# A change to a kernel

A Trainium2 kernel in Tile. Each change is traced through the code before it is run; then its result is given, and at the end why.

## The inputs

From the reference program:

~~~python
D_MODEL = 1024
BATCH = 1
SEQ = 512
DEPTH = 1
DEC_BATCH = 1
DEC_SEQ = 2048
PAST_LEN = 128
N_HEADS = 8
QK_NOPE = 64
QK_ROPE = 32
V_DIM = 64
Q_RANK = 256
KV_RANK = 128
ATTN_W = N_HEADS * V_DIM
Q_BLOCK = 128
ROPE_THETA = 10000.0
SSM_W = D_MODEL // 2
SSM_GROUP = 16
SSM_GROUPS = SSM_W // SSM_GROUP
SSM_STATE = 64
N_DIR = 2
DT_MIN = 1e-3
DT_MAX = 1e-1
IN_W = Q_RANK + KV_RANK + QK_ROPE + SSM_W
MIX_W = ATTN_W + SSM_W
D_FF = 4 * D_MODEL
EPS = 1e-6
kernel_name = "hymba_s5_mla_encoder"
_first_inputs = setup_inputs
_narrow_inputs = setup_inputs
~~~

The reference program's inputs, by name, type and shape:

~~~text
x_prompt: float32 [1, 512, 1024]
x_sample: float32 [1, 2048, 1024]
norm1_g: float32 [1, 1024]
w_in: float32 [1, 1024, 928]
q_norm_g: float32 [1, 256]
w_uq: float32 [1, 256, 768]
kv_norm_g: float32 [1, 128]
w_ukv: float32 [1, 128, 1024]
lam_re: float32 [1, 2, 32, 64]
lam_im: float32 [1, 2, 32, 64]
log_dt: float32 [1, 2, 32]
b_re: float32 [1, 2, 32, 64, 16]
b_im: float32 [1, 2, 32, 64, 16]
c_re: float32 [1, 2, 32, 16, 64]
c_im: float32 [1, 2, 32, 16, 64]
d_skip: float32 [1, 512]
w_glu: float32 [1, 512, 512]
b_glu: float32 [1, 512]
attn_out_g: float32 [1, 512]
ssm_out_g: float32 [1, 512]
w_out: float32 [1, 1024, 1024]
norm2_g: float32 [1, 1024]
w_mlp1: float32 [1, 1024, 4096]
w_mlp2: float32 [1, 4096, 1024]
final_g: float32 [1024]
~~~

## The kernel

This version passes the check below. Parts that the changes do not touch are left out, as marked.

~~~python
from contextlib import ExitStack
import numpy as np
import concourse.bass as bass
import concourse.tile as tile
from concourse import mybir
F32 = mybir.dt.float32
F32R = mybir.dt.float32r
AF = mybir.ActivationFunctionType
ALU = mybir.AluOpType
AX = mybir.AxisListType
PSUM = bass.MemoryType.PSUM
D = 1024
TP, TS = 512, 2048
T = TP + TS
NB = T // 512
H = 8
G = 32
EPS = 1e-6
SCALE = 1.0 / float(np.sqrt(96.0))
NJ = 322
FF = 4096
NG = 2
def order(n):
    return np.arange(n).reshape(n // 8, 8).T.reshape(-1)
class Build:
    def __init__(self, tc, ins, outs):
        self.tc, self.nc, self.i, self.o = tc, tc.nc, ins, outs
        self.nrow = 0
    def dma(self, out, in_):
        self.nc.sync.dma_start(out=out, in_=in_)
    def hi(self, out, in_, **kw):
        self.nc.scalar.activation(out, in_, AF.Copy, **kw)
    def lo(self, out, in_, hi, eng=None):
        (eng or self.nc.vector).tensor_tensor(out, in_, hi.bitcast(F32), ALU.subtract)
    def mm3(self, ps, wh, wl, xh, xl, start=True, stop=True):
        mm = self.nc.tensor.matmul
        mm(ps, wh, xh, start=start, stop=False)
        mm(ps, wh, xl, start=False, stop=False)
        mm(ps, wl, xh, start=False, stop=stop)
    def pool(self, es, side, name, bufs, psum=False):
        kw = {"space": PSUM} if psum else {}
        return es.enter_context(self.tc.tile_pool(name=name, bufs=bufs, side=side, **kw))
    def constants(self, pool):
        nc = self.nc
        self.ones = pool.tile([128, 128], F32, name="ones")
        nc.vector.memset(self.ones, 1.0)
        self.ident = pool.tile([128, 128], F32, name="ident")
        self.dma(self.ident, self.i["ident"])
        self.mhalf = pool.tile([128, 1], F32, name="mhalf")
        nc.vector.memset(self.mhalf, -0.5)
        self.gains = pool.tile([128, 36], F32, name="gains")
# ... lines 52 to 55 left out
    def rstd(self, out, sq, dim, ps_pool, sp, ptag="stat", tag="strow"):
        nc = self.nc
        n = sq.shape[-1]
        ps = ps_pool.tile([1, n], F32, tag=ptag, name="stat")
        nc.tensor.matmul(ps, self.ones[:, 0:1], sq, start=True, stop=True)
        row = sp.tile([1, n], F32, tag=tag, name="strow")
        nc.scalar.activation(row, ps, AF.Copy)
        c = sp.tile([128, n // 128], F32, tag="stcol", name="stcol")
        self.dma(c, row)
        nc.vector.tensor_scalar(c, c, 1.0 / dim, EPS, ALU.mult, ALU.add)
        nc.gpsimd.tensor_tensor(c, c, self.mhalf[:, 0:1].to_broadcast([128, n // 128]), ALU.pow)
        self.spread(out, c, n // 128)
    def spread(self, out, c, n):
        d = self.tc.dram_tile([128 * n], F32, name=f"row{self.nrow}")
        self.nrow += 1
        self.dma(d, c)
        self.dma(out, d.unsqueeze(0).to_broadcast([out.shape[0], 128 * n]))
    def load_w(self, pool, raw_pool, name, nk, cols, step):
        wh = pool.tile([128, nk, cols], F32R, name=name + "h")
        wl = pool.tile([128, nk, cols], F32R, name=name + "l")
        for k in range(0, nk, step):
            raw = raw_pool.tile([128, step, cols], F32, tag="wraw", name="wraw")
            self.dma(raw, self.i[name][:, k:k + step])
            self.hi(wh[:, k:k + step], raw)
            self.lo(wl[:, k:k + step], raw, wh[:, k:k + step])
        return wh, wl
    def split_x(self, x, xh, xl, k):
        self.hi(xh[:, k], x, scale=self.g1[:, k:k + 1])
        self.nc.vector.scalar_tensor_tensor(xl[:, k], x, self.g1[:, k:k + 1], xh[:, k].bitcast(F32),
                                            ALU.mult, ALU.subtract)
    def ssum(self, x, n, sp, tag):
        nc = self.nc
        w = x.shape[-1]
        sq = sp.tile([128, n, w], F32, tag=tag, name=tag)
        for k in range(n):
            nc.scalar.activation(sq[:, k], x[:, k], AF.Square)
        m = n
        while m > 1:
            m //= 2
            nc.gpsimd.tensor_tensor(sq[:, 0:m], sq[:, 0:m], sq[:, m:2 * m], ALU.add)
        return sq[:, 0]
    def project_in(self, es, name, tiles, nt, xbufs, hbufs, stats, cost):
        nc = self.nc
        S = "right"
# ... lines 100 to 110 left out
        for t0 in range(0, T, nt):
# ... lines 112 to 114 left out
            if stats:
                x = xr.tile([128, 8, nt], F32, tag="x", name="x")
# ... lines 117 to 119 left out
            else:
                xs = []
                for k in range(0, 8, 2):
                    x = xr.tile([128, 2, nt], F32, tag="x", name="x")
                    self.dma(x, self.i["xT"][:, k:k + 2, t0:t0 + nt])
                    xs += [x[:, 0], x[:, 1]]
            for k in range(8):
                h_ = xp.tile([128, nt], F32R, tag="xh", name="xh")
                l_ = xp.tile([128, nt], F32R, tag="xl", name="xl")
# ... lines 129 to 135 left out
            for c0, mm, store in tiles:
                ps = pm.tile([128, nt], F32, tag="mm", name="mm")
# ... lines 138 to 140 left out
                o = op.tile([128, nt], F32, tag="o", name="o")
# ... lines 142 to 144 left out
    def store_u(self, m):
        def store(t0, o):
            if t0 < TP:
                d = self.uT[m][:, t0 // 64:(t0 + o.shape[1]) // 64, 0:64]
                j = 64
            else:
                d = self.uT[m][:, (t0 - TP) // 256:(t0 - TP + o.shape[1]) // 256, 64:320]
                j = 256
            self.dma(d, o.rearrange("p (t j) -> p t j", j=j))
        return store
    def store_c(self, m, mm):
        def store(t0, o):
            c = t0 % 512
            self.dma(self.cT[t0 // 512][m, 0:mm, c:c + o.shape[1]], o)
        return store
    def phase_qkv(self, es):
        tc, nc = self.tc, self.nc
        S = "right"
# ... lines 163 to 171 left out
        def norm_split(src, n, gains, dim, tag):
            c = sp.tile([128, n, 512], F32, tag="c" + tag, name="c" + tag)
            self.dma(c, src.rearrange("m p t -> p m t"))
            sq = self.ssum(c, n, sp, "sq")
            r = sp.tile([128, 512], F32, tag="r" + tag, name="r" + tag)
            self.rstd(r, sq, dim, pst, sp)
            ch = sp.tile([128, n, 512], F32R, tag="ch" + tag, name="ch" + tag)
            cl = sp.tile([128, n, 512], F32R, tag="cl" + tag, name="cl" + tag)
# ... lines 180 to 184 left out
        def put(ps, store):
            o = op.tile([128, 2, 512], F32R, tag="qk", name="qk")
            self.hi(o[:, 0], ps)
            self.lo(o[:, 1], ps, o[:, 0])
            store(o.bitcast(F32))
        for b in range(NB):
            tok = slice(b * 512, (b + 1) * 512)
            cq_t = sp.tile([128, 512], F32, tag="cos", name="cos")
            sn_t = sp.tile([128, 512], F32, tag="sin", name="sin")
            sk_t = sp.tile([64, 512], F32, tag="sik", name="sik")
# ... lines 195 to 199 left out
            kr = sp.tile([64, 512], F32, tag="kr", name="kr")
            self.dma(kr, self.cT[b][3, 0:64])
            t1 = sp.tile([32, 512], F32, tag="t1", name="t1")
            t2 = sp.tile([32, 512], F32, tag="t2", name="t2")
# ... lines 204 to 206 left out
            ko = op.tile([32, 2, 512], F32R, tag="qk", name="kro")
# ... lines 208 to 211 left out
            for m in range(4):
                ps = pm.tile([128, 512], F32, tag="mm", name="mm")
                self.mm3(ps, kvh[:, 0, cols(m)], kvl[:, 0, cols(m)], ckh[:, 0], ckl[:, 0])
                def store(o, m=m):
                    self.dma(self.Ks[b][2 * m:2 * m + 2], o)
                put(ps, store)
                yield 1.2
            for t in range(4):
                ps = pm.tile([128, 512], F32, tag="mm", name="mm")
                tt = slice(t * 128, (t + 1) * 128)
                self.mm3(ps, ckh[:, 0, tt], ckl[:, 0, tt], kvh[:, 0, 512:], kvl[:, 0, 512:])
                vo = op.tile([128, 8, 2, 64], F32R, tag="qk", name="vo")
# ... lines 224 to 231 left out
            for m in (4, 5, 0, 1, 2, 3):
                ps = pm.tile([128, 512], F32, tag="mm", name="mm")
# ... lines 234 to 236 left out
                    def store(o, m=m):
                        self.dma(self.Qs[b][2 * m:2 * m + 2, 0:64], o)
                    put(ps, store)
                else:
                    c_ = sp.tile([128, 512], F32, tag=f"rc{m}", name=f"rc{m}")
                    s_ = sp.tile([128, 512], F32, tag=f"rs{m}", name=f"rs{m}")
# ... lines 243 to 250 left out
                            def store(o, r_=r_):
                                self.dma(self.Qs[b][:, 64 + 16 * r_:80 + 16 * r_], o)
                            put(c_, store)
                yield 2.0
    def cmul(self, outr, outi, ar, ai, br, bi, t, engs, conj=False):
        e1, e2 = engs
        t1, t2 = t
        e1.tensor_tensor(t1, ar, br, ALU.mult)
        e2.tensor_tensor(t2, ai, bi, ALU.mult)
        e1.tensor_tensor(outr, t1, t2, ALU.add if conj else ALU.subtract)
        e2.tensor_tensor(t1, ai, br, ALU.mult)
        e1.tensor_tensor(t2, ar, bi, ALU.mult)
        e2.tensor_tensor(outi, t1, t2, ALU.subtract if conj else ALU.add)
    def ssm_prep(self, kp, tp):
        nc = self.nc
        V, S = nc.vector, nc.scalar
        def t32(name, pool=tp, n=32):
            return pool.tile([128, n], F32, name=name)
        par = tp.tile([128, 3, 32], F32, name="par")
# ... lines 270 to 273 left out
        dt, zr, zi, er = t32("dt"), t32("zr"), t32("zi"), t32("er")
# ... lines 275 to 289 left out
        S.activation(sn, r, AF.Sin)
        S.activation(cs, r, AF.Sin, scale=0.5)
        V.tensor_tensor(cs, cs, cs, ALU.mult)
        V.tensor_scalar(cs, cs, -2.0, 1.0, ALU.mult, ALU.add)
        P = tp.tile([128, 2, 32, 9], F32, name="P")
        tm = tp.tile([128, 2, 32, 16], F32, name="tm")
        V.memset(P[:, 0, :, 0], 1.0)
        V.memset(P[:, 1, :, 0], 0.0)
        V.tensor_tensor(P[:, 0, :, 1], er, cs, ALU.mult)
        V.tensor_tensor(P[:, 1, :, 1], er, sn, ALU.mult)
        w = 1
        while w < 8:
            bc = lambda c: P[:, c, :, w:w + 1].to_broadcast([128, 32, w])
            sl = slice(1, w + 1)
            dl = slice(w + 1, 2 * w + 1)
            self.cmul(P[:, 0, :, dl], P[:, 1, :, dl], P[:, 0, :, sl], P[:, 1, :, sl], bc(0), bc(1),
                      (tm[:, 0, :, 0:w], tm[:, 1, :, 0:w]), (V, V))
            w *= 2
        e8 = tp.tile([128, 2, 32], F32, name="e8")
        ca, sa = cs, sn
        for s in range(3):
            t1 = t32("sqa")
            dst_c, dst_s = (e8[:, 0], e8[:, 1]) if s == 2 else (t32(f"c{s}"), t32(f"s{s}"))
            V.tensor_tensor(t1, sa, sa, ALU.mult)
            V.tensor_tensor(dst_c, ca, ca, ALU.mult)
# ... lines 315 to 317 left out
        self.r8 = kp.tile([128, 32], F32, name="r8")
        V.tensor_tensor(self.r8, er, er, ALU.mult)
        V.tensor_tensor(self.r8, self.r8, self.r8, ALU.mult)
        V.tensor_tensor(self.r8, self.r8, self.r8, ALU.mult)
        self.pin = kp.tile([128, 2, 32, 8], F32, name="pin")
        pw = tp.tile([128, 2, 32, 8], F32, name="pw")
# ... lines 324 to 327 left out
        self.pout = kp.tile([128, 2, 32, 8], F32, name="pout")
        bc = lambda c: e8[:, c].unsqueeze(2).to_broadcast([128, 32, 8])
        self.cmul(self.pout[:, 0], self.pout[:, 1], pw[:, 0], pw[:, 1], bc(0), bc(1),
                  (tm[:, 0, :, 0:8], tm[:, 1, :, 0:8]), (V, V), conj=True)
        V.tensor_scalar(self.pout[:, 1], self.pout[:, 1], -1.0, None, ALU.mult)
        den, am = t32("den"), t32("am")
        V.tensor_tensor(den, lre, lre, ALU.mult)
        V.tensor_tensor(am, lim, lim, ALU.mult)
        V.tensor_tensor(den, den, am, ALU.add)
        V.reciprocal(den, den)
        V.tensor_scalar(am, P[:, 0, :, 1], -1.0, None, ALU.add)
        bf = tp.tile([128, 2, 32], F32, name="bf")
        self.cmul(bf[:, 0], bf[:, 1], am, P[:, 1, :, 1], lre, lim,
                  (tm[:, 0, :, 0], tm[:, 1, :, 0]), (V, V), conj=True)
        V.tensor_tensor(bf, bf, den.unsqueeze(1).to_broadcast([128, 2, 32]), ALU.mult)
        B = tp.tile([128, 2, 32, 16], F32, name="B")
        self.dma(B, self.i["Bm"])
        self.bb = kp.tile([128, 2, 32, 16], F32, name="bb")
        bc = lambda c: bf[:, c].unsqueeze(2).to_broadcast([128, 32, 16])
        self.cmul(self.bb[:, 0], self.bb[:, 1], B[:, 0], B[:, 1], bc(0), bc(1),
                  (tm[:, 0], tm[:, 1]), (V, V))
        self.C = kp.tile([128, 2, 32, 16], F32, name="C")
        self.dma(self.C, self.i["Cm"])
        self.nCi = kp.tile([128, 32, 16], F32, name="nCi")
        V.tensor_scalar(self.nCi, self.C[:, 1], -1.0, None, ALU.mult)
        self.Dc = kp.tile([16, 32], F32, name="Dc")
        self.dma(self.Dc, self.i["Dm"])
        self.mask = kp.tile([128, 2 * NJ], F32, name="mask")
        self.dma(self.mask, self.i["mask"])
        self.Es = kp.tile([128, 2, 32, 32], F32, name="Es")
        self.Ek = kp.tile([128, 4, 3, 32], F32, name="Ek")
        E, te = self.Es, tp.tile([128, 2, 32, 16], F32, name="te")
        st_ = tp.tile([128, 2, 32], F32, name="step")
        V.tensor_copy(st_[:, 0], e8[:, 0])
        V.tensor_scalar(st_[:, 1], e8[:, 1], sgn[:, 0:1], None, ALU.mult)
        V.memset(E[:, 0, :, 0], 1.0)
        V.memset(E[:, 1, :, 0], 0.0)
        w = 1
        while w < 512:
            if w < 32:
                bc = lambda c: st_[:, c].unsqueeze(2).to_broadcast([128, 32, w])
                self.cmul(E[:, 0, :, w:2 * w], E[:, 1, :, w:2 * w], E[:, 0, :, 0:w], E[:, 1, :, 0:w],
                          bc(0), bc(1), (te[:, 0, :, 0:w], te[:, 1, :, 0:w]), (V, nc.gpsimd))
            else:
                n = {32: 0, 64: 1, 128: 2, 256: 3}[w]
                V.tensor_copy(self.Ek[:, n, 0:2], st_)
                V.tensor_scalar(self.Ek[:, n, 2], st_[:, 1], -1.0, None, ALU.mult)
            t1, nx = t32("sqe"), tp.tile([128, 2, 32], F32, tag="nx", name="nx")
            V.tensor_tensor(t1, st_[:, 1], st_[:, 1], ALU.mult)
# ... lines 377 to 382 left out
    def ssm(self, es):
        tc, nc = self.tc, self.nc
        V, S, GP = nc.vector, nc.scalar, nc.gpsimd
        L = "left"
        bp = self.pool(es, L, "sb", 1)
        wp = self.pool(es, L, "sw", 2)
        gp = self.pool(es, L, "sg", 2)
        ps_s = self.pool(es, L, "sps", 1, True)
        ps_y = self.pool(es, L, "spy", 2, True)
        NU = 2
        Ub = [bp.tile([128, NJ], F32, name=f"U{n}") for n in range(NU)]
        for u in Ub:
            V.memset(u[:, 64:65], 0.0)
            V.memset(u[:, 321:322], 0.0)
        def prep(gb):
            gs = slice(NG * gb, NG * gb + NG)
            shp = [128, NG, 8, 16]
            tm = bp.tile([128, 2, NG, 8, 16], F32, tag="tm", name="tm")
            bh = lambda x: x.unsqueeze(3).to_broadcast(shp)
            bt = lambda x: x.unsqueeze(2).to_broadcast(shp)
            M = bp.tile([128, 2, NG, 8, 16], F32, tag="M", name="M")
            self.cmul(M[:, 0], M[:, 1], bh(self.pin[:, 0, gs]), bh(self.pin[:, 1, gs]),
                      bt(self.bb[:, 0, gs]), bt(self.bb[:, 1, gs]), (tm[:, 0], tm[:, 1]), (GP, GP))
            O = bp.tile([128, 2, NG, 8, 16], F32, tag="O", name="O")
            pr, pi = bh(self.pout[:, 0, gs]), bh(self.pout[:, 1, gs])
            cr, ci, cn = bt(self.C[:, 0, gs]), bt(self.C[:, 1, gs]), bt(self.nCi[:, gs])
            GP.tensor_tensor(tm[:, 0], pr, cr, ALU.mult)
            GP.tensor_tensor(tm[:, 1], pi, ci, ALU.mult)
            GP.tensor_tensor(O[:, 0], tm[:, 0], tm[:, 1], ALU.add)
            GP.tensor_tensor(tm[:, 0], pi, cr, ALU.mult)
            GP.tensor_tensor(tm[:, 1], pr, cn, ALU.mult)
            GP.tensor_tensor(O[:, 1], tm[:, 0], tm[:, 1], ALU.add)
            Of = O.rearrange("p c g t h -> p c g (t h)")
            Oh = wp.tile([128, 2, NG, 128], F32R, tag="Oh", name="Oh")
            Ol = wp.tile([128, 2, NG, 128], F32R, tag="Ol", name="Ol")
            self.hi(Oh, Of)
            self.lo(Ol, Of, Oh, GP)
            Mf = M.rearrange("p c g t h -> p c g (t h)")
            dd = bp.tile([16, NG, 16], F32, tag="dd", name="dd")
            V.tensor_tensor(dd, self.ident[0:16, 0:16].unsqueeze(1).to_broadcast([16, NG, 16]),
                            self.Dc[:, gs].unsqueeze(2).to_broadcast([16, NG, 16]), ALU.mult)
            ws = bp.tile([128, 2, NG, 16], F32, tag="ws", name="ws")
            for d in range(2):
                kw = ps_y.tile([128, NG, 16], F32, tag="y", name="kw")
                ds = slice(64 * d, 64 * d + 64)
                for g in range(NG):
                    gg = NG * gb + g
                    nc.tensor.matmul(kw[:, g], Mf[ds, 0, g], self.C[ds, 0, gg], start=True, stop=False)
                    if d == 1:
                        us = slice(0, 64)
                        nc.tensor.matmul(kw[0:16, g], Mf[us, 0, g, 112:128], self.C[us, 0, gg], start=False, stop=False)
                        nc.tensor.matmul(kw[0:16, g], Mf[us, 1, g, 112:128], self.nCi[us, gg], start=False, stop=False)
                        nc.tensor.matmul(kw[0:16, g], self.ident[0:16, 0:16], dd[:, g], start=False, stop=False)
                    nc.tensor.matmul(kw[:, g], Mf[ds, 1, g], self.nCi[ds, gg], start=False, stop=True)
                V.tensor_copy(ws[:, d], kw)
            W = self.Wd[gb]
            for g in range(NG):
                st0 = W[g].rearrange("k r h -> r k h")
                self.dma(st0[7:15], ws[:, 1, g])
                self.dma(st0[0:7], ws[0:112, 0, g])
            Tr = bp.tile([128, NG, 128], F32, tag="Tr", name="Tr")
            for g in range(NG):
                src = bass.AP(tensor=W.tensor, offset=W.offset + g * 3840,
                              ap=[[16, 8], [240, 16], [1, 128]])
                self.dma(Tr[:, g], src)
            Th = wp.tile([128, NG, 128], F32R, tag="Th", name="Th")
            Tl = wp.tile([128, NG, 128], F32R, tag="Tl", name="Tl")
            self.hi(Th, Tr)
            self.lo(Tl, Tr, Th, GP)
            Mh = wp.tile([128, 2, NG, 128], F32R, tag="Mh", name="Mh")
            Ml = wp.tile([128, 2, NG, 128], F32R, tag="Ml", name="Ml")
            for c in range(2):
                tr = ps_y.tile([128, NG, 128], F32, tag="y", name="tr")
                for g in range(NG):
                    nc.tensor.transpose(tr[:, g], Mf[:, c, g], self.ident)
                self.hi(Mh[:, c], tr)
                self.lo(Ml[:, c], tr, Mh[:, c])
            return Oh, Ol, Th, Tl, Mh, Ml
        for gb in range(G // NG):
            if gb * NG == 16:
                yield "u23"
            Oh, Ol, Th, Tl, Mh, Ml = prep(gb)
            yield 0.0
            for g in range(NG):
                gg = NG * gb + g
                U = Ub[gg % NU]
                m_, g8 = gg // 8, gg % 8
                src = self.uT[m_][16 * g8:16 * g8 + 16].rearrange("h t j -> t h j")
                self.dma(U[:, 0:64], src[:, :, 0:64])
                self.dma(U[:, 65:321], src[:, :, 64:320])
                Uh = gp.tile([128, NJ], F32R, tag="Uh", name="Uh")
                Ul = gp.tile([128, NJ], F32R, tag="Ul", name="Ul")
                self.hi(Uh, U)
                self.lo(Ul, U, Uh, GP)
                E = gp.tile([128, 3, NJ], F32, tag="E", name="E")
                GP.tensor_copy(E[:, 0:2, 0:32], self.Es[:, :, gg])
                te = bp.tile([128, 2, 2, 128], F32, tag="te", name="te")
                for n, w in enumerate((32, 64, 128, 256)):
                    k = min(w, NJ - w)
                    er, ei, en = (self.Ek[:, n, c, gg:gg + 1] for c in range(3))
                    S.activation(te[:, 1, 0, 0:k], E[:, 1, 0:k], AF.Copy, scale=en)
                    S.activation(te[:, 1, 1, 0:k], E[:, 0, 0:k], AF.Copy, scale=ei)
                    S.activation(te[:, 0, :, 0:k], E[:, 0:2, 0:k], AF.Copy, scale=er)
                    GP.tensor_tensor(E[:, 0:2, w:w + k], te[:, 0, :, 0:k], te[:, 1, :, 0:k], ALU.add)
                S.activation(E[:, 2], E[:, 1], AF.Copy, scale=-1.0)
                dec = gp.tile([128, 2 * NJ], F32, tag="dec", name="dec")
                S.activation(dec, self.mask, AF.Copy, scale=self.r8[:, gg:gg + 1])
                Eb = E[:, 0:1].to_broadcast([128, 2, NJ])
                St = ps_s.tile([128, 2, 512], F32, tag="S", name="S")
                for c in range(2):
                    self.mm3(St[:, c, 0:NJ], Mh[:, c, g], Ml[:, c, g], Uh, Ul)
                Sv = St[:, :, 0:NJ]
                r1 = gp.tile([128, 2, NJ], F32, tag="r1", name="r1")
                V.tensor_tensor(r1, Sv, Eb, ALU.mult)
                V.tensor_tensor(Sv, Sv, E[:, 2:0:-1], ALU.mult)
                V.tensor_tensor(r1, Sv[:, ::-1], r1, ALU.add)
                rf, Yf = r1.rearrange("p c j -> p (c j)"), St.rearrange("p c j -> p (c j)")
                V.memset(Yf[:, 1:2 * NJ + 1:2 * NJ - 1], 0.0)
                V.tensor_tensor_scan(Yf[0:64, 2:2 * NJ + 2], dec[0:64], rf[0:64], 0.0, ALU.mult, ALU.add)
                V.tensor_tensor_scan(Yf[64:128, 2 * NJ - 1::-1], dec[64:128, ::-1], rf[64:128, ::-1], 0.0,
                                     ALU.mult, ALU.add)
                Yv = Yf[:, 1:2 * NJ + 1].rearrange("p (c j) -> p c j", c=2)
                x1 = gp.tile([128, 2, NJ], F32, tag="x1", name="x1", bufs=1)
                V.tensor_tensor(x1, Yv, Eb, ALU.mult)
                V.tensor_tensor(Yv, Yv, E[:, 1:3], ALU.mult)
                V.tensor_tensor(Yv, Yv, x1[:, ::-1], ALU.add)
                Xh = gp.tile([128, 2, NJ], F32R, tag="Xh", name="Xh")
                Xl = gp.tile([128, 2, NJ], F32R, tag="Xl", name="Xl")
                self.hi(Xh, Yv)
                self.lo(Xl, Yv, Xh)
                yp = ps_y.tile([128, NJ], F32, tag="y", name="yp")
                self.mm3(yp, Th[:, g], Tl[:, g], Uh, Ul, True, False)
                for c in range(2):
                    self.mm3(yp, Oh[:, 1 - c, g], Ol[:, 1 - c, g], Xh[:, c], Xl[:, c], False, c == 1)
                ge = gp.tile([128, NJ], F32, tag="ge", name="ge")
                S.activation(ge, yp, AF.Gelu_apprx_tanh)
                dst = self.gT[gg // 8][16 * g8:16 * g8 + 16].rearrange("h t j -> t h j")
                self.dma(dst[:, :, 0:64], ge[:, 0:64])
                self.dma(dst[:, :, 64:320], ge[:, 65:321])
                yield 8.5
    def glu(self, es):
        tc, nc = self.tc, self.nc
        L = "left"
        wp = self.pool(es, L, "gw", 1)
        rp = self.pool(es, L, "gr", 1)
        gp = self.pool(es, L, "gg", 2)
        op = self.pool(es, L, "go", 2)
        pm = self.pool(es, L, "gps", 2, True)
        wh, wl = self.load_w(wp, rp, "w_glu", 4, 512, 2)
        bg = wp.tile([128, 2, 4], F32, name="bg")
        self.dma(bg[:, 0], self.i["b_glu"])
        nc.vector.tensor_scalar(bg[:, 1], bg[:, 0], 0.5, None, ALU.mult)
        for b in range(NB):
            g = gp.tile([128, 4, 512], F32, tag="g", name="g")
            for m in range(4):
                gv = g[:, m].rearrange("p (t j) -> p t j", j=(64 if b == 0 else 256))
                for t in range(8 if b == 0 else 2):
                    tt, cols = (t, slice(0, 64)) if b == 0 else (2 * b - 2 + t, slice(64, 320))
                    self.dma(gv[:, t], self.gT[m][:, 7 - tt, cols])
            gh = gp.tile([128, 4, 512], F32R, tag="gh", name="gh")
            gl = gp.tile([128, 4, 512], F32R, tag="gl", name="gl")
            self.hi(gh, g)
            self.lo(gl, g, gh)
            for m in range(4):
                c = slice(128 * m, 128 * m + 128)
                ps = pm.tile([128, 512], F32, tag="mm", name="mm")
                for k in range(4):
                    self.mm3(ps, wh[:, k, c], wl[:, k, c], gh[:, k], gl[:, k], k == 0, k == 3)
                th = op.tile([128, 512], F32, tag="th", name="th")
                nc.scalar.activation(th, ps, AF.Tanh, scale=0.5, bias=bg[:, 1, m:m + 1])
                nc.vector.tensor_scalar(th, th, 0.5, 0.5, ALU.mult, ALU.add)
                so = op.tile([128, 512], F32, tag="so", name="so")
                nc.vector.tensor_tensor(so, th, g[:, m], ALU.mult)
                self.dma(self.sT[b][:, m], so)
                yield 2.6
    def attention(self, es):
        tc, nc = self.tc, self.nc
        V, S, GP, PE = nc.vector, nc.scalar, nc.gpsimd, nc.tensor
        R = "right"
        cp = self.pool(es, R, "tc", 1)
        qp = self.pool(es, R, "tq", 2)
        pp = self.pool(es, R, "tp", 2)
        ep = self.pool(es, R, "te", 1)
        ps_s = self.pool(es, R, "tps", 2, True)
        ps_a = self.pool(es, R, "tpa", 1, True)
        Vt = [cp.tile([128, 16, 3, 64], F32R, name=f"V{n}") for n in range(2)]
        Kt = [cp.tile([97, 2, TS], F32R, name=f"K{n}") for n in range(2)]
        onesel = cp.tile([128, 2, 128], F32, name="onesel")
        for e in range(2):
            V.memset(onesel[:, e, 64 * (1 - e):64 * (1 - e) + 64], 1.0)
            V.memset(onesel[:, e, 64 * e:64 * e + 64], 0.0)
            V.tensor_copy(Vt[e][:, :, 0 if e else 2], self.ones[:, 0:64].unsqueeze(1).to_broadcast([128, 16, 64]))
            V.tensor_copy(Kt[e][96:97, 0], self.ones[96:97, 0:1].to_broadcast([1, TS]))
        jobs = [(0, 1, (0,), h) for h in range(H)]
        for qb in ((1, 2), (3, 4)):
            jobs += [(1, 4, qb, h) for h in range(H)]
        def load(job):
            kb, nk, qb, h = job
            e = h % 2
            q = qp.tile([97, 2, 1024], F32R, tag="q", name="q")
# ... lines 583 to 592 left out
        def maxpass(job, tl):
# ... lines 594 to 597 left out
            mx = ep.tile([128, 8, 4], F32, tag="mx", name="mx")
            for i in range(nt):
                for c in range(nk):
                    ps = ps_s.tile([128, 512], F32, tag="s", name="m")
# ... lines 602 to 605 left out
            if nk > 1:
                m1 = ep.tile([128, 8], F32, tag="m1", name="m1")
# ... lines 608 to 610 left out
            ps = ps_s.tile([128, 512], F32, tag="s", name="mt")
            PE.transpose(ps[0:nt, 0:128], m1[:, 0:nt], self.ident)
            nm = ep.tile([8, 128], F32R, tag="nm", name="nm")
# ... lines 614 to 616 left out
        def main(job, tl):
# ... lines 618 to 623 left out
            for qi, b in enumerate(qbs):
                qs = slice(qi * 512, (qi + 1) * 512)
                A = ps_a.tile([128, 512], F32, tag="A", name="A")
                Bk = ps_a.tile([128, 512], F32, tag="B", name="B")
                acc = ep.tile([128, 512], F32, tag="acc", name="acc")
                pend = []
                def pv(i, ph, pl, last):
                    PE.matmul(A, va(i).rearrange("p a d -> p (a d)"), ph, start=(i == 0), stop=last)
                    PE.matmul(Bk, vb(i).rearrange("p a d -> p (a d)"), pl, start=(i == 0), stop=False)
                prev = None
                for i in range(nkt):
                    ks = slice(i * 128, (i + 1) * 128)
                    ps = ps_s.tile([128, 512], F32, tag="s", name="s")
# ... lines 637 to 639 left out
                    ph = pp.tile([128, 512], F32R, tag="ph", name="ph")
                    pl = pp.tile([128, 512], F32R, tag="pl", name="pl")
# ... lines 642 to 658 left out
                al = ep.tile([128, 512], F32, tag="al", name="al")
                bt = ep.tile([128, 512], F32, tag="bt", name="bt")
# ... lines 661 to 689 left out
    def mlp_pools(self, es):
        L = "left"
        self.mt = self.pool(es, L, "mt", 3)
        self.mr = self.pool(es, L, "mr", 3)
        self.mw = self.pool(es, L, "mw", 5)
        self.mz = self.pool(es, L, "mz", 4)
        self.mp = self.pool(es, L, "mp", 4, True)
    def split(self, dst_h, dst_l, src, eng=None):
        self.hi(dst_h, src)
        self.lo(dst_l, src, dst_h, eng)
    def wsplit(self, src, eng=None):
        wh = self.mw.tile([128, 8, 128], F32R, tag="wh", name="wh")
        wl = self.mw.tile([128, 8, 128], F32R, tag="wl", name="wl")
        for k in (slice(0, 4), slice(4, 8)):
            raw = self.mr.tile([128, 4, 128], F32, tag="wr", name="wr")
            self.dma(raw, src[:, k])
            self.split(wh[:, k], wl[:, k], raw, eng)
        return wh, wl
    def t512(self, shape=(128, 512)):
        return self.mt.tile(list(shape), F32, tag="t", name="t")
    def sumsq(self, xs):
        nc = self.nc
        acc = self.mt.tile([128, 512], F32, tag="r", name="acc", bufs=1)
        for k, x in enumerate(xs):
            if k == 0:
                nc.scalar.activation(acc, x, AF.Square)
                continue
            t = self.t512()
            nc.scalar.activation(t, x, AF.Square)
            nc.gpsimd.tensor_tensor(acc, acc, t, ALU.add)
        return acc
    def norm(self, xs, dim):
        r = self.mt.tile([128, 512], F32, tag="r", name="r", bufs=1)
        self.rstd(r, self.sumsq(xs), dim, self.mp, self.mt, "p", "t")
        return r
    def mlp_pre(self, b, hx):
        nc = self.nc
        V, S, GP = nc.vector, nc.scalar, nc.gpsimd
        tok = slice(b * 512, (b + 1) * 512)
        x = hx.tile([128, 8, 512], F32, tag="xa", name="xa")
        h = hx.tile([128, 8, 512], F32R, tag="h", name="h")
        l = hx.tile([128, 8, 512], F32R, tag="l", name="l")
        cs = self.mt.tile([128, 8, 4], F32, tag="cs", name="cs", bufs=1)
# ... lines 733 to 754 left out
        for m in range(8):
            wh, wl = self.wsplit(self.i["w_out"][m])
            ps = self.mp.tile([128, 512], F32, tag="p", name="ps")
# ... lines 758 to 762 left out
        h = hx.tile([128, 8, 512], F32R, tag="h", name="h")
        l = hx.tile([128, 8, 512], F32R, tag="l", name="l")
# ... lines 765 to 770 left out
    def mlp(self, b, inside=None):
        nc = self.nc
        V, S, GP = nc.vector, nc.scalar, nc.gpsimd
        st = self.streams[b]
        hs, ls, xa = st
        def hidden(f):
            wh, wl = self.wsplit(self.i["w1"][f], GP)
            ps = self.mp.tile([128, 512], F32, tag="p", name="ps")
            for k in range(8):
                self.mm3(ps, wh[:, k], wl[:, k], hs[:, k], ls[:, k], k == 0, k == 7)
            t = self.t512()
            S.activation(t, ps, AF.Relu)
            V.tensor_tensor(t, ps, t, ALU.mult)
            zh = self.mz.tile([128, 512], F32R, tag="zh", name="zh")
            zl = self.mz.tile([128, 512], F32R, tag="zl", name="zl")
            self.split(zh, zl, t)
            return zh, zl
        def project(f, zs):
            ws = [self.wsplit(self.i["w2"][f + j]) for j in range(2)]
            for m in range(8):
                ps = self.mp.tile([128, 512], F32, tag="p", name="ps")
                for j, ((wh, wl), (zh, zl)) in enumerate(zip(ws, zs)):
                    self.mm3(ps, wh[:, m], wl[:, m], zh, zl, j == 0, j == 1)
                V.tensor_tensor(xa[:, m], ps, xa[:, m], ALU.add)
                if m % 2:
                    yield 2.6
# ... lines 797 to 806 left out
    def mlp_tail(self, b):
        xa = self.streams[b][2]
        r = self.norm([xa[:, k] for k in range(8)], D)
        for k in range(8):
            t = self.t512()
            self.nc.vector.scalar_tensor_tensor(t, xa[:, k], self.gf[:, k:k + 1], r, ALU.mult, ALU.mult)
            self.dma(self.o["yT"][:, k, b * 512:(b + 1) * 512], t)
        yield 2.0
# ... lines 815 to 817 left out
        self.uT = [d([128, 8, 320], F32, name=f"uT{m}") for m in range(4)]
        self.gT = [d([128, 8, 320], F32, name=f"gT{m}") for m in range(4)]
# ... lines 820 to 827 left out
        self.sums = [d([8, 512], F32, name=f"sum{b}") for b in range(NB)]
    def left(self, upto):
        with ExitStack() as keep:
            kp = self.pool(keep, "left", "sk", 1)
            self.rs1 = kp.tile([128, NB, 512], F32, name="rs1")
# ... lines 833 to 847 left out
            def ahead(b, need):
                nonlocal hr
                yield need
                if hr is None:
                    yield "attend"
                    hr = self.pool(es_r, "right", "hr", 1)
                yield from self.mlp_pre(b, hr if b % 2 == 0 else hl)
# ... lines 855 to 860 left out
    def right(self, upto):
# ... lines 862 to 873 left out
        if upto < 3:
            return
        with ExitStack() as es:
            yield from self.attention(es)
        self.flags.add("attend")
    def run(self, upto=99):
        self.scratch()
        self.flags = set()
        with ExitStack() as root:
            self.constants(self.pool(root, "left", "const", 1))
            drive([self.left(upto), self.right(upto)], self.flags)
def drive(threads, flags):
    state = [[0.0, i, g, None] for i, g in enumerate(threads)]
    while state:
        ready = [s for s in state if s[3] is None or s[3] in flags]
        s = min(ready)
        if s[3] is not None:
            s[0] = max(s[0], max(o[0] for o in state))
            s[3] = None
            continue
        try:
# ... lines 895 to 898 left out
        if isinstance(r, str):
            s[3] = r
        else:
            s[0] += r or 0.0
def layouts(inputs):
    f = {k: np.asarray(v) for k, v in inputs.items()}
    A = np.ascontiguousarray
    xs = [f["x_prompt"][0][order(TP)], f["x_sample"][0][order(TS)]]
    x = np.concatenate(xs, 0)
    d = {}
    d["xT"] = A(x.T.reshape(8, 128, T).transpose(1, 0, 2))
    w = f["w_in"][0].reshape(8, 128, 928).transpose(1, 0, 2)
    d["w_u"] = A(w[:, :, 416:672])
    kr = w[:, :, 384:416]
    d["w_r"] = A(np.concatenate([w[:, :, 672:928], w[:, :, 0:384], kr, kr[:, :, 16:32], kr[:, :, 0:16]], 2))
    uq = f["w_uq"][0].reshape(2, 128, 8, 96).transpose(1, 0, 2, 3)
    d["w_uq"] = A(np.concatenate([uq[..., 0:64].reshape(128, 2, 512), uq[..., 64:80].reshape(128, 2, 128),
                                  uq[..., 80:96].reshape(128, 2, 128)], 2))
    kv = f["w_ukv"][0].reshape(1, 128, 8, 128).transpose(1, 0, 2, 3)
    d["w_ukv"] = A(np.concatenate([kv[..., 0:64].reshape(128, 1, 512), kv[..., 64:].reshape(128, 1, 512)], 2))
    col = lambda v: v.reshape(-1, 128).T
    d["gains"] = A(np.concatenate([col(f["norm1_g"][0]), col(f["norm2_g"][0]), col(f["final_g"]),
                                   col(f["attn_out_g"][0]), col(f["ssm_out_g"][0]), col(f["q_norm_g"][0]),
                                   col(f["kv_norm_g"][0]), np.zeros((128, 1), np.float32)], 1))
    pos = np.concatenate([order(TP), order(TS)]).astype(np.float32)
    inv = (np.float32(10000.0) ** (-np.arange(0, 32, 2, dtype=np.float32) / np.float32(32))).astype(np.float32)
    ang = inv[:, None] * pos[None, :]
    cos, sin = np.cos(ang).astype(np.float32), np.sin(ang).astype(np.float32)
    d["cosT"] = A(np.tile(cos, (8, 1)))
    d["sinT"] = A(np.tile(sin, (8, 1)))
    d["sinK"] = A(np.concatenate([-sin, sin], 0))
    d["ident"] = np.eye(128, dtype=np.float32)
    dn = lambda v: v.transpose(0, 2, 1).reshape(128, 32)
    ldt = np.broadcast_to(f["log_dt"][0][:, None, :], (2, 64, 32)).reshape(128, 32)
    d["par"] = A(np.stack([dn(f["lam_re"][0]), dn(f["lam_im"][0]), ldt], 1))
    d["sgn"] = np.repeat(np.array([[1.0], [-1.0]], np.float32), 64, 0)
    d["Bm"] = A(np.stack([f[k][0].transpose(0, 2, 1, 3).reshape(128, 32, 16) for k in ("b_re", "b_im")], 1))
    d["Cm"] = A(np.stack([f[k][0].transpose(0, 3, 1, 2).reshape(128, 32, 16) for k in ("c_re", "c_im")], 1))
    d["Dm"] = A(f["d_skip"][0].reshape(32, 16).T)
    mask = np.ones((128, 2, NJ), np.float32)
    mask[:, :, [64, 321]] = 0.0
    mask[0:64, :, [0, 65]] = 0.0
    mask[64:128, :, [63, 320]] = 0.0
    d["mask"] = mask.reshape(128, 2 * NJ)
    d["w_glu"] = A(f["w_glu"][0].reshape(4, 128, 512).transpose(1, 0, 2))
    d["b_glu"] = A(f["b_glu"][0].reshape(4, 128).T)
    d["w_out"] = A(f["w_out"][0].reshape(8, 128, 8, 128).transpose(2, 1, 0, 3))
    d["w1"] = A(f["w_mlp1"][0].reshape(8, 128, 32, 128).transpose(2, 1, 0, 3))
    d["w2"] = A(f["w_mlp2"][0].reshape(32, 128, 8, 128))
    return d
def finish(yT):
    y = np.asarray(yT).transpose(1, 0, 2).reshape(D, T).T
    outs = []
    for y_, n in ((y[:TP], TP), (y[TP:], TS)):
        o = np.empty((1, n, D), np.float32)
        o[0, order(n)] = y_
        outs.append(o)
    return tuple(outs)
def kernel(**inputs):
    import concourse.bacc as bacc
    from concourse.bass_utils import run_bass_kernel_spmd
    nc = bacc.Bacc("TRN2", target_bir_lowering=False, num_devices=1)
    arrays = layouts(inputs)
    ins = {k: nc.dram_tensor(k, v.shape, mybir.dt.from_np(v.dtype), kind="ExternalInput").ap()
           for k, v in arrays.items()}
    outs = {"yT": nc.dram_tensor("yT", (128, 8, T), F32, kind="ExternalOutput").ap()}
    with tile.TileContext(nc) as tc:
        Build(tc, ins, outs).run()
    r = run_bass_kernel_spmd(nc, [arrays], core_ids=[0])
    return finish(r.results[0]["yT"])
~~~

## The check

Each version is built for the chip and then run in the instruction-level simulator with its race detector on. The run must end, and the outputs must be finite and agree with the reference within bounds. A version can fail by a data race, a semaphore race, a deadlock, NaN or inf, wrong values, a read of memory that it has not written, or a refusal by the build. The simulator fills memory that was never written with NaN and refuses most reads of bytes that still belong to an earlier tile. Tile gives a tile its slot at its first write; tiles of one tag take their slots in the order in which the code first writes them, while other ready work may be reordered; a deadlock over slots is found when the kernel is built. The race detector takes semaphore waits and drains, with what follows from them, as order. Queue order serves between TensorE's matmuls and transposes, except in the row-tile case below; on another engine it does not order a compute instruction's write after an earlier compute instruction's read, whatever the distance. It also counts as data races, when nothing orders them, two engines on one PSUM bank and 32-partition quadrant, reads included; two matmuls from different row tiles of one tiling mode into one bank and quadrant; and two Pool instructions in which different Q7 cores both read or both write the same 16 partitions, the cores being counted from each operand's start partition. A wait on an engine's compute instruction covers its earlier compute instructions. Most reads of SBUF or PSUM bytes last written under another tensor's name are refused, padding included.

## Change 1, to the kernel above

~~~diff
--- before.py
+++ after.py
@@ -352,7 +352,7 @@
         V.tensor_scalar(self.nCi, self.C[:, 1], -1.0, None, ALU.mult)
         self.Dc = kp.tile([16, 32], F32, name="Dc")
         self.dma(self.Dc, self.i["Dm"])
-        self.mask = kp.tile([128, 2 * NJ], F32, name="mask")
+        self.mask = kp.tile([128, NJ], F32, name="mask")
         self.dma(self.mask, self.i["mask"])
         self.Es = kp.tile([128, 2, 32, 32], F32, name="Es")
         self.Ek = kp.tile([128, 4, 3, 32], F32, name="Ek")
@@ -388,7 +388,8 @@
         wp = self.pool(es, L, "sw", 2)
         gp = self.pool(es, L, "sg", 2)
         ps_s = self.pool(es, L, "sps", 1, True)
-        ps_y = self.pool(es, L, "spy", 2, True)
+        ps_y = self.pool(es, L, "spy", 1, True)
+        ps_d = self.pool(es, L, "spd", 1, True)
         NU = 2
         Ub = [bp.tile([128, NJ], F32, name=f"U{n}") for n in range(NU)]
         for u in Ub:
@@ -422,19 +423,20 @@
             V.tensor_tensor(dd, self.ident[0:16, 0:16].unsqueeze(1).to_broadcast([16, NG, 16]),
                             self.Dc[:, gs].unsqueeze(2).to_broadcast([16, NG, 16]), ALU.mult)
             ws = bp.tile([128, 2, NG, 16], F32, tag="ws", name="ws")
+            kw = ps_y.tile([128, 2, NG, 16], F32, tag="y", name="kw")
             for d in range(2):
-                kw = ps_y.tile([128, NG, 16], F32, tag="y", name="kw")
                 ds = slice(64 * d, 64 * d + 64)
                 for g in range(NG):
                     gg = NG * gb + g
-                    nc.tensor.matmul(kw[:, g], Mf[ds, 0, g], self.C[ds, 0, gg], start=True, stop=False)
+                    nc.tensor.matmul(kw[:, d, g], Mf[ds, 0, g], self.C[ds, 0, gg], start=True, stop=False)
                     if d == 1:
                         us = slice(0, 64)
-                        nc.tensor.matmul(kw[0:16, g], Mf[us, 0, g, 112:128], self.C[us, 0, gg], start=False, stop=False)
-                        nc.tensor.matmul(kw[0:16, g], Mf[us, 1, g, 112:128], self.nCi[us, gg], start=False, stop=False)
-                        nc.tensor.matmul(kw[0:16, g], self.ident[0:16, 0:16], dd[:, g], start=False, stop=False)
-                    nc.tensor.matmul(kw[:, g], Mf[ds, 1, g], self.nCi[ds, gg], start=False, stop=True)
-                V.tensor_copy(ws[:, d], kw)
+                        z = kw[0:16, d, g]
+                        nc.tensor.matmul(z, Mf[us, 0, g, 112:128], self.C[us, 0, gg], start=False, stop=False)
+                        nc.tensor.matmul(z, Mf[us, 1, g, 112:128], self.nCi[us, gg], start=False, stop=False)
+                        nc.tensor.matmul(z, self.ident[0:16, 0:16], dd[:, g], start=False, stop=False)
+                    nc.tensor.matmul(kw[:, d, g], Mf[ds, 1, g], self.nCi[ds, gg], start=False, stop=True)
+            V.tensor_copy(ws, kw)
             W = self.Wd[gb]
             for g in range(NG):
                 st0 = W[g].rearrange("k r h -> r k h")
@@ -451,75 +453,91 @@
             self.lo(Tl, Tr, Th, GP)
             Mh = wp.tile([128, 2, NG, 128], F32R, tag="Mh", name="Mh")
             Ml = wp.tile([128, 2, NG, 128], F32R, tag="Ml", name="Ml")
+            tr = ps_y.tile([128, 2, NG, 128], F32, tag="y", name="tr")
             for c in range(2):
-                tr = ps_y.tile([128, NG, 128], F32, tag="y", name="tr")
                 for g in range(NG):
-                    nc.tensor.transpose(tr[:, g], Mf[:, c, g], self.ident)
-                self.hi(Mh[:, c], tr)
-                self.lo(Ml[:, c], tr, Mh[:, c])
+                    nc.tensor.transpose(tr[:, c, g], Mf[:, c, g], self.ident)
+            self.hi(Mh, tr)
+            self.lo(Ml, tr, Mh)
             return Oh, Ol, Th, Tl, Mh, Ml
-        for gb in range(G // NG):
-            if gb * NG == 16:
-                yield "u23"
-            Oh, Ol, Th, Tl, Mh, Ml = prep(gb)
-            yield 0.0
-            for g in range(NG):
-                gg = NG * gb + g
-                U = Ub[gg % NU]
-                m_, g8 = gg // 8, gg % 8
-                src = self.uT[m_][16 * g8:16 * g8 + 16].rearrange("h t j -> t h j")
-                self.dma(U[:, 0:64], src[:, :, 0:64])
-                self.dma(U[:, 65:321], src[:, :, 64:320])
-                Uh = gp.tile([128, NJ], F32R, tag="Uh", name="Uh")
-                Ul = gp.tile([128, NJ], F32R, tag="Ul", name="Ul")
-                self.hi(Uh, U)
-                self.lo(Ul, U, Uh, GP)
-                E = gp.tile([128, 3, NJ], F32, tag="E", name="E")
-                GP.tensor_copy(E[:, 0:2, 0:32], self.Es[:, :, gg])
-                te = bp.tile([128, 2, 2, 128], F32, tag="te", name="te")
-                for n, w in enumerate((32, 64, 128, 256)):
-                    k = min(w, NJ - w)
-                    er, ei, en = (self.Ek[:, n, c, gg:gg + 1] for c in range(3))
-                    S.activation(te[:, 1, 0, 0:k], E[:, 1, 0:k], AF.Copy, scale=en)
-                    S.activation(te[:, 1, 1, 0:k], E[:, 0, 0:k], AF.Copy, scale=ei)
-                    S.activation(te[:, 0, :, 0:k], E[:, 0:2, 0:k], AF.Copy, scale=er)
-                    GP.tensor_tensor(E[:, 0:2, w:w + k], te[:, 0, :, 0:k], te[:, 1, :, 0:k], ALU.add)
-                S.activation(E[:, 2], E[:, 1], AF.Copy, scale=-1.0)
-                dec = gp.tile([128, 2 * NJ], F32, tag="dec", name="dec")
-                S.activation(dec, self.mask, AF.Copy, scale=self.r8[:, gg:gg + 1])
-                Eb = E[:, 0:1].to_broadcast([128, 2, NJ])
-                St = ps_s.tile([128, 2, 512], F32, tag="S", name="S")
-                for c in range(2):
-                    self.mm3(St[:, c, 0:NJ], Mh[:, c, g], Ml[:, c, g], Uh, Ul)
-                Sv = St[:, :, 0:NJ]
-                r1 = gp.tile([128, 2, NJ], F32, tag="r1", name="r1")
-                V.tensor_tensor(r1, Sv, Eb, ALU.mult)
-                V.tensor_tensor(Sv, Sv, E[:, 2:0:-1], ALU.mult)
-                V.tensor_tensor(r1, Sv[:, ::-1], r1, ALU.add)
-                rf, Yf = r1.rearrange("p c j -> p (c j)"), St.rearrange("p c j -> p (c j)")
-                V.memset(Yf[:, 1:2 * NJ + 1:2 * NJ - 1], 0.0)
-                V.tensor_tensor_scan(Yf[0:64, 2:2 * NJ + 2], dec[0:64], rf[0:64], 0.0, ALU.mult, ALU.add)
-                V.tensor_tensor_scan(Yf[64:128, 2 * NJ - 1::-1], dec[64:128, ::-1], rf[64:128, ::-1], 0.0,
+        def front(gg):
+            U = Ub[gg % NU]
+            m_, g8 = gg // 8, gg % 8
+            src = self.uT[m_][16 * g8:16 * g8 + 16].rearrange("h t j -> t h j")
+            self.dma(U[:, 0:64], src[:, :, 0:64])
+            self.dma(U[:, 65:321], src[:, :, 64:320])
+            Uh = gp.tile([128, NJ], F32R, tag="Uh", name="Uh")
+            Ul = gp.tile([128, NJ], F32R, tag="Ul", name="Ul")
+            self.hi(Uh, U)
+            self.lo(Ul, U, Uh, GP)
+            E = gp.tile([128, 3, NJ], F32, tag="E", name="E")
+            GP.tensor_copy(E[:, 0:2, 0:32], self.Es[:, :, gg])
+            te = bp.tile([128, 2, 2, 128], F32, tag="te", name="te")
+            for n, w in enumerate((32, 64, 128, 256)):
+                k = min(w, NJ - w)
+                er, ei, en = (self.Ek[:, n, c, gg:gg + 1] for c in range(3))
+                S.activation(te[:, 1, 0, 0:k], E[:, 1, 0:k], AF.Copy, scale=en)
+                S.activation(te[:, 1, 1, 0:k], E[:, 0, 0:k], AF.Copy, scale=ei)
+                S.activation(te[:, 0, :, 0:k], E[:, 0:2, 0:k], AF.Copy, scale=er)
+                GP.tensor_tensor(E[:, 0:2, w:w + k], te[:, 0, :, 0:k], te[:, 1, :, 0:k], ALU.add)
+            S.activation(E[:, 2], E[:, 1], AF.Copy, scale=-1.0)
+            dec = ps_d.tile([128, NJ], F32, tag="dec", name="dec")
+            S.activation(dec, self.mask, AF.Copy, scale=self.r8[:, gg:gg + 1])
+            return Uh, Ul, E, dec
+        def core(gg, ws, fr):
+            g = gg % NG
+            m_, g8 = gg // 8, gg % 8
+            Oh, Ol, Th, Tl, Mh, Ml = ws
+            Uh, Ul, E, dec = fr
+            Eb = E[:, 0:1].to_broadcast([128, 2, NJ])
+            St = ps_s.tile([128, 2, 512], F32, tag="S", name="S")
+            for c in range(2):
+                self.mm3(St[:, c, 0:NJ], Mh[:, c, g], Ml[:, c, g], Uh, Ul)
+            Sv = St[:, :, 0:NJ]
+            r1 = gp.tile([128, 2, NJ], F32, tag="r1", name="r1")
+            V.tensor_tensor(r1, Sv, Eb, ALU.mult)
+            V.tensor_tensor(Sv, Sv, E[:, 2:0:-1], ALU.mult)
+            V.tensor_tensor(r1, Sv[:, ::-1], r1, ALU.add)
+            rf, Yf = r1.rearrange("p c j -> p (c j)"), St.rearrange("p c j -> p (c j)")
+            V.memset(Yf[:, 1:2 * NJ + 1:2 * NJ - 1], 0.0)
+            for c in range(2):
+                f_, e_ = slice(c * NJ, c * NJ + NJ), c * NJ + NJ
+                V.tensor_tensor_scan(Yf[0:64, 2 + c * NJ:2 + e_], dec[0:64], rf[0:64, f_], 0.0,
                                      ALU.mult, ALU.add)
-                Yv = Yf[:, 1:2 * NJ + 1].rearrange("p (c j) -> p c j", c=2)
-                x1 = gp.tile([128, 2, NJ], F32, tag="x1", name="x1", bufs=1)
-                V.tensor_tensor(x1, Yv, Eb, ALU.mult)
-                V.tensor_tensor(Yv, Yv, E[:, 1:3], ALU.mult)
-                V.tensor_tensor(Yv, Yv, x1[:, ::-1], ALU.add)
-                Xh = gp.tile([128, 2, NJ], F32R, tag="Xh", name="Xh")
-                Xl = gp.tile([128, 2, NJ], F32R, tag="Xl", name="Xl")
-                self.hi(Xh, Yv)
-                self.lo(Xl, Yv, Xh)
-                yp = ps_y.tile([128, NJ], F32, tag="y", name="yp")
-                self.mm3(yp, Th[:, g], Tl[:, g], Uh, Ul, True, False)
-                for c in range(2):
-                    self.mm3(yp, Oh[:, 1 - c, g], Ol[:, 1 - c, g], Xh[:, c], Xl[:, c], False, c == 1)
-                ge = gp.tile([128, NJ], F32, tag="ge", name="ge")
-                S.activation(ge, yp, AF.Gelu_apprx_tanh)
-                dst = self.gT[gg // 8][16 * g8:16 * g8 + 16].rearrange("h t j -> t h j")
-                self.dma(dst[:, :, 0:64], ge[:, 0:64])
-                self.dma(dst[:, :, 64:320], ge[:, 65:321])
-                yield 8.5
+            for c in (1, 0):
+                f_, e_ = slice(c * NJ, c * NJ + NJ), c * NJ + NJ
+                back = slice(e_ - 1, c * NJ - 1 if c else None, -1)
+                V.tensor_tensor_scan(Yf[64:128, back], dec[64:128, ::-1], rf[64:128, back], 0.0,
+                                     ALU.mult, ALU.add)
+            Yv = Yf[:, 1:2 * NJ + 1].rearrange("p (c j) -> p c j", c=2)
+            x1 = gp.tile([128, 2, NJ], F32, tag="x1", name="x1", bufs=1)
+            V.tensor_tensor(x1, Yv, Eb, ALU.mult)
+            V.tensor_tensor(Yv, Yv, E[:, 1:3], ALU.mult)
+            V.tensor_tensor(Yv, Yv, x1[:, ::-1], ALU.add)
+            Xh = gp.tile([128, 2, NJ], F32R, tag="Xh", name="Xh")
+            Xl = gp.tile([128, 2, NJ], F32R, tag="Xl", name="Xl")
+            self.hi(Xh, Yv)
+            self.lo(Xl, Yv, Xh)
+            yp = ps_y.tile([128, NJ], F32, tag="y", name="yp")
+            self.mm3(yp, Th[:, g], Tl[:, g], Uh, Ul, True, False)
+            for c in range(2):
+                self.mm3(yp, Oh[:, 1 - c, g], Ol[:, 1 - c, g], Xh[:, c], Xl[:, c], False, c == 1)
+            ge = gp.tile([128, NJ], F32, tag="ge", name="ge")
+            S.activation(ge, yp, AF.Gelu_apprx_tanh)
+            dst = self.gT[gg // 8][16 * g8:16 * g8 + 16].rearrange("h t j -> t h j")
+            self.dma(dst[:, :, 0:64], ge[:, 0:64])
+            self.dma(dst[:, :, 64:320], ge[:, 65:321])
+        ws, fr = {0: prep(0)}, {0: front(0)}
+        for gg in range(G):
+            gb = gg // NG
+            if gg % NG == 0 and gb + 1 < G // NG:
+                ws[gb + 1] = prep(gb + 1)
+            if gg + 1 < G:
+                if gg + 1 == 16:
+                    yield "u23"
+                fr[gg + 1] = front(gg + 1)
+            core(gg, ws[gb], fr.pop(gg))
+            yield 8.5
     def glu(self, es):
         tc, nc = self.tc, self.nc
         L = "left"
@@ -935,11 +953,11 @@
     d["Bm"] = A(np.stack([f[k][0].transpose(0, 2, 1, 3).reshape(128, 32, 16) for k in ("b_re", "b_im")], 1))
     d["Cm"] = A(np.stack([f[k][0].transpose(0, 3, 1, 2).reshape(128, 32, 16) for k in ("c_re", "c_im")], 1))
     d["Dm"] = A(f["d_skip"][0].reshape(32, 16).T)
-    mask = np.ones((128, 2, NJ), np.float32)
-    mask[:, :, [64, 321]] = 0.0
-    mask[0:64, :, [0, 65]] = 0.0
-    mask[64:128, :, [63, 320]] = 0.0
-    d["mask"] = mask.reshape(128, 2 * NJ)
+    mask = np.ones((128, NJ), np.float32)
+    mask[:, [64, 321]] = 0.0
+    mask[0:64, [0, 65]] = 0.0
+    mask[64:128, [63, 320]] = 0.0
+    d["mask"] = mask
     d["w_glu"] = A(f["w_glu"][0].reshape(4, 128, 512).transpose(1, 0, 2))
     d["b_glu"] = A(f["b_glu"][0].reshape(4, 128).T)
     d["w_out"] = A(f["w_out"][0].reshape(8, 128, 8, 128).transpose(2, 1, 0, 3))
~~~

### Trace

1. Hunks in order.
- Hunk 1: `self.mask` shrinks to [128, 322], SBUF pool `kp`.
- Hunk 2: PSUM pool `spy` goes from 2 slots to 1; new PSUM pool `spd`, 1 slot.
- Hunk 3: `kw` becomes one tile [128, 2, 2, 16], tag "y", for both `d`; one copy to `ws`.
- Hunk 4a: `tr` becomes one tile [128, 2, 2, 128], tag "y"; one `hi`, one `lo`.
- Hunk 4b: the loop body splits into `front` and `core`; `dec` moves to PSUM, [128, 322], tag "dec"; two scans become four; `prep(gb + 1)` and `front(gg + 1)` are written before `core(gg)`.
- Hunk 5: host mask becomes [128, 322].

2. Mask. Tile, host array and `dec` are all [128, 322]. The old halves were identical, so the values are unchanged. The DMA writes it whole.

3. PSUM space. Before: `St` 4096 B = 2 banks, "y" 2 slots = 2 banks, total 4. After: `St` 2, "y" 1 slot sized by `tr`, 2·2·128·4 = 2048 B = 1 bank, `dec` 1288 B = 1 bank, total 4. No growth.

4. Operands of `dec`. ScalarE writes fp32 into PSUM, a 4-byte dtype, which is legal. Each scan has `dec` (PSUM) and `rf` (SBUF `r1`) as tensor inputs; the Trainium skill, "PSUM — Partial Sum Buffer", allows VectorE one tensor input from PSUM. `Yf` is only the output. All operands of one scan start at partition 0 or all at 64. Legal.

5. Scan indices. Forward c=0 writes `Yf` 2..323 from `rf` 0..321; c=1 writes 324..645 from 322..643; together 2..645, as the old `2:2 * NJ + 2` = 2:646. Backward c=1: `slice(643, 321, -1)` = 643..322; c=0: `slice(321, None, -1)` = 321..0. Does the restart at 0.0 alter a value? Forward c=1 starts at column 0, where `mask[0:64, [0, 65]] = 0.0`; backward c=0 starts at column 321, where `mask[:, [64, 321]] = 0.0`. The carried state was multiplied by zero at both points, so the results agree. The memset hits columns 1 and 644, and `Yv` reads 1..644, all written.

6. Single "y" slot. Write order: kw(0), tr(0), kw(1), tr(1), yp(0), yp(1), kw(2), tr(2), yp(2), yp(3), and so on to yp(31). Readers: `V.tensor_copy(ws, kw)`, `hi`/`lo` of `tr`, the Gelu of `yp`. `tr(1)` frees only when `Mh`, `Ml` of block 1 are written: `sw` has 2 slots, blocks 0 and 1 fit. Block 2's `Mh` needs block 0's slot, read by the `St` matmuls of core(0) and core(1), both written earlier than prep(2). `Oh`, `Th` of block 2 wait on yp(1)'s matmuls, which precede kw(2) in the tag order. No cycle through "y" and `sw` by data alone.

7. Written-bits in `kw`. Groups run in order (d0,g0), (d0,g1), (d1,g0), (d1,g1), columns 0, 16, 32, 48. Each `start=True` clears the bank's bits, but the earlier group has already ended, and data stay. All 64 columns on 128 partitions are written before the copy. `tr` transposes never accumulate; four outputs of 512 B fill the bank exactly.

8. Row tiles in `kw`. d=0 matmuls read `Mf[0:64]`, row tile 0; d=1 opens with `Mf[64:128, 0, g]`, row tile 64. Both have K=64 and 128 output partitions, one tiling mode. Before, each `d` had its own tile. Now the last d=0 matmul, `kw[:, 0, 1]`, is followed directly on TensorE by `kw[:, 1, 0]`, same bank, all four quadrants. The copy that stood after d=0 is gone, and no other engine touches `kw` in between. The same skill page says different row tiles may not access one bank at the same time and leaves the ordering to software; the check gives queue order no force there. Columns are disjoint, 16..31 against 32..47, and no data dependency supplies a wait. This is a race if the kernel reaches the simulator, at prep(0). Within d=1, row 64 writes with 128 outputs and row 0 writes with 16 outputs differ in tile shape, and (d1,g0) to (d1,g1) are both row 64.

9. Single `dec` slot. Program order: front(0) writes dec(0); at gg=0, `fr[1] = front(1)` writes dec(1) before `core(0)`, whose four scans read dec(0). With `spd` at 1 slot, dec(1) waits for the release of dec(0), which is after core(0)'s scans. Do those scans need anything behind dec(1)? They need `r1` (VectorE), from `St` (TensorE), from `Mh`, `Ml` of prep(0) and `Uh`, `Ul`, `E` of front(0). All of these precede dec(1) in program order. `St`(0) is the first tile of its tag; `r1` has 2 slots. The ScalarE work of core(0), `self.hi(Xh, Yv)` and the Gelu, follows the scans and is not needed by them.

10. Middle trip, gg=2. Order: prep(2), front(3), core(2). dec(3) waits on the scans of core(2). These need `St`(2), whose slot frees after `hi(Xh, Yv)` and `lo(Xl, Yv, Xh)` of core(1), written before front(3); and dec(2), written in trip 1 after the scans of core(1). In trip 1, dec(2) stands ahead of core(1)'s `hi(Xh)`, but waits only on core(1)'s scans, which need `St`(0) freed by core(0), earlier than front(2). The chain always points backwards on ScalarE. `dec` is the last instruction of `front` and the only write in its tag, so no tag order ties it to other work. Last trip, gg=31: no front, core(31) reads dec(31). No slot cycle forms.

11. Other look-ahead tags. `Uh`, `Ul`, `E` have 2 slots: front(gg+1) takes the slot of gg−1, whose core is already written. `Ub[gg % 2]` is rewritten after its `hi`/`lo` reads, tracked on the same tile. `te`, `tm`, `M`, `O`, `ws`, `Tr`, `dd` have 1 slot and are read inside their own function. No SBUF tile is added; `dec` leaves `sg`.

12. `yield "u23"`. It now comes before front(16), the first reader of `uT[2]`; prep(8) moves ahead of it at gg=16? prep(gb+1) runs at even gg, so prep(8) is at gg=14, and it reads no `uT`. `drive`, `left`, `right` and `scratch` (`Wd`) are partly left out and are not judged.

13. Engine pairs on one bank. dec: ScalarE writes, VectorE reads, a tracked dependency. `tr`: `lo` reads `Mh`, so VectorE follows ScalarE's read.

14. Weighing. Space, operands and scan values close. The single `dec` slot is the candidate for a build-time deadlock, which would come first, but steps 9 and 10 find no cycle. The merged `kw` puts matmuls from row tiles 0 and 64 into one bank with only queue order between them, in every prep and on every schedule. The forecast is a data race on that PSUM bank at prep(0).

Verdict before the run: it fails with a data race (chance of passing: 12 in 100).

### Result

The version failed with a data race.

~~~text
PsumBankConflict: PSUM bank conflict (core 0): PE WRITE(kw_1103) and the earlier PE WRITE(kw_1103) both use PSUM bank 2, partitions 0-31, and nothing orders them: the earlier instruction is PE instruction #78 and engine PE is only synchronized with PE instructions through #44. PSUM collision: two Tensor Engine matmuls from different row tiles (stationary operands at SBUF partitions 0 and 64, tiling mode 64x128) write the same PSUM bank quadrant (partitions 0-127 and 0-127) without ordering. The PE array runs different row tiles of one tiling mode concurrently; on trn2 this is NRT error 1004 (PSUM_COLLISION) at 4 or more fp32 columns per matmul and silently wrong sums at 1-2 columns.
Prior Instruction I-1107 :  PE Matmult out=[dt.float32@kw_1103_set+16:[[64, 128], [1, 16]]] in=[dt.float32@nCi_253_set+16:[[512, 64], [1, 16]], dt.float32@M_1082_set+384:[[512, 64], [1, 128]]] start_tensor_calc=False stop_tensor_calc=True tile_size=(64, 128) tile_position=(0, 0) 
Current Instruction I-1108 :  PE Matmult out=[dt.float32@kw_1103_set+32:[[64, 128], [1, 16]]] in=[dt.float32@C_251_set+65536:[[1024, 64], [1, 16]], dt.float32@M_1082_set+32768:[[512, 64], [1, 128]]] start_tensor_calc=True stop_tensor_calc=False tile_size=(64, 128) tile_position=(64, 0) 
~~~

## Trying a fix

Step 8 found it: I-1107 is the last d=0 matmul, `kw[:, 0, 1]` at offset 16, row tile 0; I-1108 opens d=1, `kw[:, 1, 0]` at offset 32, row tile 64. Both write `kw_1103` in mode 64x128, without a wait.

~~~diff
--- before.py
+++ after.py
@@ -424,6 +424,6 @@
                             self.Dc[:, gs].unsqueeze(2).to_broadcast([16, NG, 16]), ALU.mult)
             ws = bp.tile([128, 2, NG, 16], F32, tag="ws", name="ws")
-            kw = ps_y.tile([128, 2, NG, 16], F32, tag="y", name="kw")
             for d in range(2):
+                kw = ps_y.tile([128, 2, NG, 16], F32, tag="y", name="kw")
                 ds = slice(64 * d, 64 * d + 64)
                 for g in range(NG):
@@ -437,5 +437,5 @@
                         nc.tensor.matmul(z, self.ident[0:16, 0:16], dd[:, g], start=False, stop=False)
                     nc.tensor.matmul(kw[:, d, g], Mf[ds, 1, g], self.nCi[ds, gg], start=False, stop=True)
-            V.tensor_copy(ws, kw)
+                V.tensor_copy(ws[:, d], kw[:, d])
             W = self.Wd[gb]
             for g in range(NG):
~~~

With one "y" slot, the d=1 tile must wait for the copy of the d=0 tile, and that copy waits for the d=0 matmuls, so the row tiles are ordered through VectorE. PSUM stays at four banks, and only the written half of each `kw` is read. Each prep gains one slot handover, whose copy needs only earlier work. The remaining risk is a later fault in the look-ahead that this early race hid. Chance of passing: 83 in 100.

The patched version passed the check.

The run confirms the cure: the d=0 and d=1 matmuls are now ordered through the copy and release of the one "y" slot. It does not test the look-ahead or the `dec` move alone, and the patched version was not run on a chip. It gives up the single `kw` for both directions with its one copy; half of each `kw` stays unused.

## Why change 1 failed

The rule stands in the message and in the Trainium skill, "PSUM — Partial Sum Buffer": different row tiles of one tiling mode must not write one bank and quadrant unordered. Before the change each `d` had its own `kw` tile in the two-slot `spy`: another bank, or a slot released by a copy. The failing version should collide on a chip too: both sources give error 1004 from 4 fp32 columns, and these write 16 (not run).

The trace in hindsight. Step 8 decided it, naming the pair that the message reports.

Step 9 holds a false sentence, "All of these precede dec(1) in program order": `St` and `r1` are written in `core(0)`, after `front(1)`; only `Mh`, `Ml`, `Uh`, `Ul`, `E` precede it. Its conclusion stands: the build found no cycle, and the patched version keeps the single `dec` slot.

Step 8's reliance on differing tile shapes within d=1 agrees with the check: the patched version keeps those matmuls in one bank and passed. Step 12 left the partly printed `drive`, `left`, `right` and `scratch` unjudged.

To carry over. When several PSUM tiles are merged into one, list the start partition and tile shape of the stationary operand of every matmul that now shares the bank. Two matmuls from different row tiles of one tiling mode must not write one bank and quadrant without a wait or an explicit drain between them, even on disjoint columns.
